# A change to a kernel

A Trainium2 kernel in raw Bass. Each change is traced through the code before it is run; then its result is given, and at the end why.

## The inputs

From the reference program:

~~~python
D_MODEL = 1024
BATCH = 1
SEQ = 256
DEPTH = 2
ATTN_HEADS = 4
HEAD_DIM = 64
ATTN_W = ATTN_HEADS * 2 * HEAD_DIM
ROT_DIM = HEAD_DIM // 4
ROPE_THETA = 500000.0
Q_BLOCK = 128
CONV_W = 512
CONV_K = 31
D_FF = ((int(math.ceil(8 * D_MODEL / 3)) + 255) // 256) * 256
N_BRANCH = 2
Q_OFF = 0
K_OFF = Q_OFF + ATTN_W
V_OFF = K_OFF + ATTN_W
C_OFF = V_OFF + ATTN_W
G_OFF = C_OFF + 2 * CONV_W
N_IN = G_OFF + N_BRANCH * D_MODEL
N_MOD = 6
DEPTH_2 = 1
POOL_WIDTH = D_MODEL // 2
POOL_WINDOWS = (2, 4, 8, 16)
POOL_GROUPS = len(POOL_WINDOWS)
POOL_GC = POOL_WIDTH // POOL_GROUPS
ATTN_HEADS_2 = (D_MODEL // 2) // HEAD_DIM
ATTN_WIDTH = ATTN_HEADS_2 * HEAD_DIM
MOBA_BLOCK = 256
MOBA_TOPK = 3
QUERY_CHUNK = 64
ROT_DIM_2 = HEAD_DIM // 4
IN_WIDTH = 2 * POOL_WIDTH + 4 * ATTN_WIDTH + N_BRANCH * D_MODEL
EPS = 1e-6
CHUNK = 64
D_MIX = D_MODEL
CONV_GROUPS = 8
CONV_GROUP_DIM = 64
W_CONV = CONV_GROUPS * CONV_GROUP_DIM
CONV_K_3 = 3
LRU_HEADS = 8
LRU_HEAD_DIM = 64
LRU_CONV_K = 4
def setup_inputs(seed=0):
    out = dict(first_inputs(seed))
    for name, value in second_inputs(seed + 1).items():
        if name != "x":
            out[name + "_2"] = value
    for name, value in third_inputs(seed + 2).items():
        if name != "x":
            out[name + "_3"] = value
    return out
def setup_inputs(seed=0):
    import zlib
    import numpy as np
    out = dict(_drawn_inputs(seed))
    spreads = {}
    factors = {'conv_ln_g': 3.943,
     'b_ada_2': 3.833,
     'norm_final_3': 8.089,
     'lru_ba_3': 18.063,
     'lru_bx_3': 3.463,
     'lambda_q2': 2.707,
     'subln_g': 5.196,
     'conv_ln_b': 6.854,
     'norm2_g': 2.85,
     'g_norm_2': 3.162,
     'pool_scale_2': 2.843}
    for name, (base, spread) in spreads.items():
        noise = np.random.default_rng([zlib.crc32(name.encode()), seed]).standard_normal(out[name].shape)
        drawn = base * np.exp(spread * noise) if base else spread * noise
        out[name] = __import__('jax').numpy.asarray(drawn.astype(out[name].dtype))
    for name, factor in factors.items():
        out[name] = (out[name] * factor).astype(out[name].dtype)
    return out
~~~

## The kernel

This version passes the check below. Parts that the changes do not touch are left out, as marked.

~~~python
import math
from contextlib import ExitStack
import concourse.bass as bass
from concourse import mybir
ALU = mybir.AluOpType
ACT = mybir.ActivationFunctionType
AX = mybir.AxisListType
F32 = mybir.dt.float32
F32R = mybir.dt.float32r
I32 = mybir.dt.int32
P = 128
D = 1024
KD = D // P
S = 256
T = S // P
W = 512
KW = W // P
NT = 512
# ... lines 19 to 26 left out
E = 8
# ... lines 28 to 35 left out
COL = {}
for _name, _rows in PARAM_ROWS:
    COL[_name] = sum(COL_ROWS for _, COL_ROWS in PARAM_ROWS[:len(COL)])
PARAM_TILES = -(-sum(_rows for _, _rows in PARAM_ROWS) // P)
def shape_constants():
    import numpy as np
    ident = np.eye(P, dtype=np.float32)
# ... lines 43 to 48 left out
    before = (np.arange(P)[:, None] < np.arange(P)[None, :]).astype(np.float32)
    iota = np.broadcast_to(np.arange(P, dtype=np.float32), (P, P))
# ... lines 51 to 63 left out
class Plan:
# ... lines 65 to 70 left out
        self.count = {"act": 0, "dve": 0}
# ... lines 72 to 80 left out
    def weight(self, src):
# ... lines 82 to 94 left out
def halves(src, width):
    rows = src.shape[1]
    h = rows // 2
    return [(slice(0, h * width), src[:, 0:h, :]), (slice(h * width, 2 * h * width), src[:, h:rows, :])]
def column_chunks(w, n0, rows=KD, r0=0):
    t = tiles(w)
    return [halves(t[:, k:k + 4, n0:n0 + NT], NT) for k in range(r0, r0 + rows, 4)]
def build(nc, a, out):
    plan = Plan()
    at3 = {}
# ... lines 105 to 151 left out
        at3[k] = len(plan.chunks)
# ... lines 153 to 257 left out
    PLACE = [n for n, entry in enumerate(plan.seq) if entry[0] == "w"]
    FIRST_PART = {}
    for n, (k, j) in enumerate(SLICES):
        FIRST_PART[k, j] = sum(2 if SLICES[m][1] in (2, 5) else 1 for m in range(n))
    UNSPLIT = sorted(plan.unsplit)
    def split_chunks(k):
        return k + 1 - sum(1 for m in UNSPLIT if m <= k)
    def freed_by_rests(n):
# ... lines 266 to 271 stand in the diff
        def sb(name, shape, dt=F32):
            return ctx.enter_context(nc.sbuf_tensor(name, shape, dt))
        sems = {}
        def sem(name):
            if name not in sems:
                sems[name] = ctx.enter_context(nc.semaphore(name))
            return sems[name]
        raw = sb("raw", [P, RAW, 2048])
# ... lines 280 to 282 left out
        xn = sb("xn", [P, T, D])
        hT = sb("hT", [P, KD, S])
        hTh = sb("hTh", [P, KD, S], F32R)
        hTl = sb("hTl", [P, KD, S], F32R)
        cst = sb("cst", [P, 6, P])
        ident, rot, tri, before, iota = (cst[:, i, :] for i in range(5))
        freq = cst[:, 5, 0:2]
        ones = sb("ones", [P, P])
        prm = sb("prm", [P, PARAM_TILES * P])
        trig = sb("trig", [P, 2, S])
        gbc = sb("gbc", [P, 2, D])
        aTh = sb("aTh", [P, 2, S], F32R)
# ... lines 295 to 298 left out
        aw = sb("aw", [P, 3072])
        oT = sb("oT", [P, KW, S])
        sm = sb("sm", [P, 288])
        pair = [ctx.enter_context(nc.psum_tensor(f"pair{i}", [P, 2, 512], F32)) for i in range(3)]
        tb = [ctx.enter_context(nc.psum_tensor(f"tb{i}", [P, 512], F32)) for i in range(2)]
# ... lines 304 to 311 left out
        ss, rstd = sm[:, 0:2], sm[:, 2:4]
# ... lines 313 to 325 left out
        tmp8 = sm[:, 88:120]
        lam4 = sm[0:1, 120:124]
        pos = sm[:, 128:144].rearrange("p (t e) -> p t e", t=T)
        comb = sm[:, 144:160].rearrange("p (t e) -> p t e", t=T)
        sel = sm[:, 160:176].rearrange("p (t e) -> p t e", t=T)
        lg = sm[:, 192:208].rearrange("p (t e) -> p t e", t=T)
        w8 = sm[:, 176:192].rearrange("p (t e) -> p t e", t=T)
        o8 = sm[:, 208:224].rearrange("p (t e) -> p t e", t=T)
        m2 = sm[:, 224:226]
        m1 = sm[:, 226:228]
# ... lines 336 to 341 stand in the diff
                self.eng, self.sem, self.n = eng, sem(name), 0
            def did(self, ins):
                self.n += 1
                ins.then_inc(self.sem, 1)
            def now(self):
                self.eng.wait_ge(self.sem, self.n)
        class At:
# ... lines 349 to 356 left out
            def count(self, d=0):
# ... lines 358 to 366 left out
        heads_done, rests_done, chunk_used = sem("heads_done"), sem("rests_done"), sem("chunk_used")
        job_done, evac = sem("job_done"), {"act": sem("evac_act"), "dve": sem("evac_dve")}
# ... lines 369 to 373 left out
        def col8(name, l):
            return pcol(name, 8 * l, 8)
        def jobs_done(name):
            n = plan.jobs[name][0]
            return sum(1 for m in plan.order[:n + 1] if not plan.jobs[m][2])
# ... lines 379 to 388 left out
        def over(ap, shape, axis):
            return ap.unsqueeze(axis).to_broadcast(shape)
# ... lines 391 to 407 left out
        G = gat[:, :, :].rearrange("p t n -> p (t n)")
        upu = G[:, 0:KW * (3 + S)].rearrange("p (g s) -> p g s", s=3 + S)
        lru_a = G[:, 1036:2060].rearrange("p (g s) -> p g s", s=S)
        lru_t = G[:, 2060:3084].rearrange("p (g s) -> p g s", s=S)
        aw4 = [aw[:, i * 1024:(i + 1) * 1024].rearrange("p (g s) -> p g s", s=S) for i in range(3)]
        kq = [qkv[:, i, :].rearrange("p (g s) -> p g s", s=S) for i in range(3)]
        praw = aw[:, 1024:1024 + PARAM_TILES * P].rearrange("p (c n) -> p c n", n=P)
# ... lines 415 to 425 stand in the diff
        FFN_SUMS = {(0, 2): ((0, 5, 0), (0, 5, 1)), (0, 4): ((1, 3),), (0, 5): ((1, 4),), (0, 7): ((1, 2, 0), (1, 2, 1)),
                    (0, 9): ((1, 0),), (0, 10): ((1, 1),),
                    (1, 4): ((1, 5, 0), (1, 5, 1)), (1, 5): ((2, 0),), (1, 7): ((2, 1),), (1, 8): ((2, 2, 0), (2, 2, 1))}
        def accumulator(n):
            k, j = SLICES[n]
            if (k, j) == (0, 3):
                return xn[:, 1, :]
# ... lines 433 to 445 left out
        def _(sp):
            sp.dma_start(praw, a["params"].rearrange("(c p) n -> p c n", p=P)).then_inc(sem("params_landed"), 16)
            sp.dma_start(cst[:, :, :], a["square"].rearrange("p (c n) -> p c n", n=P)).then_inc(sem("const_landed"), 16)
            def load(place, waited, landed_sem, parts, freed=rests_done):
                wait(sp, freed, waited)
                for part, src in parts:
# ... lines 452 to 454 left out
                    sp.dma_start(dst, src).then_inc(landed_sem, 16)
            for n, (_, _, parts) in enumerate(plan.seq):
                if n == 2:
                    sp.dma_start(x[:, :, :], a["x"][0].rearrange("(t p) n -> p t n", p=P)).then_inc(sem("x_landed"), 16)
# ... lines 459 to 467 left out
            def load_expert(it, e):
# ... lines 469 to 473 left out
                def dn(k, s):
                    c = At(MOE0 + k, it, PER)
                    load(c.place, c.placed(-RAW), landed[c.raw], [(slice(0, D), ed[:, bass.ds(e * KF + 2 * s, 1), :]),
                                                                  (slice(D, 2 * D), ed[:, bass.ds(e * KF + 2 * s + 1, 1), :])])
                gu(0, 0, 0)
                gu(1, 0, 1)
                for s in range(STEPS3 - 1):
# ... lines 481 to 486 stand in the diff
            sp.wait_ge(sem("windows_ready"), 1)
            more = sp.value_load(wins[0:1, 0:1], min_val=0, max_val=1)
            with sp.If(more):
                with sp.Fori(0, E) as e:
                    load_expert(e + E, e)
            for k in range(2):
                c = At(MOE0 + k)
                sp.wait_ge(rests_done, more * (E * PER) + (E * PER + freed_by_rests(c.place - RAW)))
                for j in range(2):
                    sp.dma_start(raw[:, c.raw, 8 * j:8 * j + 8], a["square"][:, 8 * j:8 * j + 8]).then_inc(landed[c.raw], 16)
        @block.gpsimd
        def _(pool):
            own = Ops(pool, "pool_own")
            pool.memset(ones[:, :], 1.0).then_inc(sem("ones_ready"), 1)
            own.did(pool.memset(upad[:, :, :], 0.0))
            own.now()
            pool.sem_inc(sem("pads_zero"), 1)
            for i, name in enumerate(("lambda_q1", "lambda_k1", "lambda_q2", "lambda_k2")):
                pool.dma_start(lamrow[:, i, :, 0:64], a[name].unsqueeze(0)).then_inc(sem("lambdas_landed"), 16)
            pool.dma_start(posi, a["positions"][0:1, :].to_broadcast([P, S])).then_inc(sem("positions_landed"), 16)
            def gate_bias(k, j):
                src = a["ada_b"][k:k + 1, :] if k < 2 else a["b_ada_2"][0:1, :]
                pool.dma_start(gbc[:, j // 3, :], src[:, j * D:(j + 1) * D].to_broadcast([P, D])).then_inc(sem(f"gate_bias{k}_{j}"), 16)
            gate_bias(0, 2)
# ... lines 511 to 516 stand in the diff
            gate_bias(2, 2)
            pool.dma_start(final_g, a["final_g"].unsqueeze(0).to_broadcast([P, D])).then_inc(sem("final_g_landed"), 16)
            pool.dma_start(angle, a["rows"][4:5, :].to_broadcast([P, S])).then_inc(sem("angle_landed"), 16)
            pool.wait_ge(sem("block_done"), 1)
            pool.wait_ge(htl_ready, plan.splits["norm4.11"])
            pool.dma_start(invcnt, a["rows"][0:4, :].unsqueeze(0).to_broadcast([P, 4, S])).then_inc(sem("pool_landed"), 16)
            pool.dma_start(wgrp, a["w_pool_grp_2"][0].rearrange("g c d -> c g d")).then_inc(sem("pool_landed"), 16)
            pool.wait_ge(job_done, jobs_done("pool"))
            pool.dma_start(gbc[:, 1, :], a["g_final_2"].unsqueeze(0).to_broadcast([P, D])).then_inc(sem("final_g_landed"), 16)
            pool.wait_ge(sem("block_done"), 2)
            pool.dma_start(gbc[:, 1, :], a["norm_final_3"].unsqueeze(0).to_broadcast([P, D])).then_inc(sem("final_g_landed"), 16)
            own.did(pool.memset(gbc[:, 0, :], 0.0))
            own.now()
            for l in range(2):
                if l == 1:
                    pool.wait_ge(job_done, jobs_done("lrui0"))
                for i, name in enumerate(("lru_wa_3", "lru_wx_3")):
                    src = a[name][l].rearrange("(g h) i j -> h i g j", h=2)
                    for h in range(2):
# ... lines 536 to 541 stand in the diff
        @block.scalar
        def _(act):
            own = Ops(act, "act_own")
            fed = [0]
            tally = {"squared": 0, "half": 0, "mean": 0, "scaled": 0}
            def make_head(c):
                act.wait_ge(landed[c.raw], c.landed())
                wait(act, chunk_used, c.count(-SPL))
                act.activation(head[:, c.split, :], raw[:, c.raw, :], ACT.Copy).then_inc(heads_done, 1)
# ... lines 551 to 555 left out
            def job(name):
                feed(last_chunk(name) + 1 + AHEAD)
                act.wait_ge(chunk_used, last_chunk(name) + 1)
                return bank(name)
            def split(name, lo, hi, toks=slice(0, S)):
                act.wait_ge(sem("hT_ready"), plan.splits[name])
                act.activation(hTh[:, lo:hi, toks], hT[:, lo:hi, toks], ACT.Copy).then_inc(hth_ready, 1)
            def split_attn(name, part):
                act.wait_ge(sem("hT_ready"), plan.splits[f"{name}.{part}"])
                act.activation((aTh, hTh)[part][:, 2 * part:2 * part + 2, :], hT[:, 2 * part:2 * part + 2, :], ACT.Copy).then_inc(hth_ready, 1)
            def square(src, col):
# ... lines 567 to 569 left out
                act.activation(out_, src, ACT.Square, scale=D ** -0.5, accum_out=col).then_inc(sem("squared"), 1)
# ... lines 571 to 589 left out
            def first_root(t):
                act.activation(rstd[:, t:t + 1], squares[:, t, 1:2], ACT.Sqrt, bias=first_mean[:, t:t + 1]).then_inc(sem("root"), 1)
# ... lines 592 to 650 left out
            def score_exps(k):
                act.wait_ge(job_done, jobs_done(f"score0.{k}"))
                act.activation(scores_of(k, 0), bank(f"score0.{k}")[:, :, :].rearrange("p r (g n) -> p (r g) n", n=P), ACT.Copy,
                               scale=0.125).then_inc(evac["act"], 1)
                for h, part in enumerate("ab"):
# ... lines 656 to 658 left out
                    act.activation(dst, bank(name)[:, :, :].rearrange("p r (g s) -> p r g s", s=S), ACT.Copy,
                                   scale=0.125).then_inc(evac["act"], 1)
# ... lines 661 to 717 left out
            def channel_silu(l):
                act.wait_ge(job_done, jobs_done(f"lnback{l}"))
                for g in range(KW):
                    ins = act.activation(hT[:, 4 + g, :], flat4(bank(f"lnback{l}"))[:, g, :], ACT.Silu,
                                         scale=pcol("conv_ln_g", 4 * l + g), bias=pcol("conv_ln_b", 4 * l + g))
# ... lines 723 to 827 left out
            for l in range(2):
# ... lines 829 to 832 left out
                for i, (name, bias) in enumerate((("lrur", "lru_ba_3"), ("lrui", "lru_bx_3"))):
                    act.wait_ge(job_done, jobs_done(f"{name}{l}"))
# ... lines 835 to 845 left out
                act.activation(lru_t, lru_t, ACT.Sqrt, scale=-1.0).then_inc(sem("b_root"), 1)
# ... lines 847 to 853 left out
                if l == 0:
                    ffn(*DENSE[2])
                    norm_of_ffn(7, *DENSE[2])
# ... lines 857 to 896 stand in the diff
        def _(dve):
            own = Ops(dve, "dve_own")
            did, now = own.did, own.now
# ... lines 900 to 903 left out
            def make_rest(c):
                dve.wait_ge(heads_done, c.heads())
                dve.tensor_tensor(rest[:, c.split, :], raw[:, c.raw, :], head[:, c.split, :].bitcast(F32),
                                  ALU.subtract).then_inc(rests_done, 1)
            def mod_chunk(n):
# ... lines 909 to 928 left out
                if q == 3:
                    dve.wait_ge(rests_done, freed_by_rests(n))
                    dve.sem_inc(sem("acc_ready"), 1)
# ... lines 932 to 964 left out
            def job(name):
                feed(last_chunk(name) + 1 + AHEAD)
                dve.wait_ge(chunk_used, last_chunk(name) + 1)
                return bank(name)
            def split_rest(name, lo, hi):
                dve.wait_ge(hth_ready, plan.splits[name])
                dve.tensor_tensor(hTl[:, lo:hi, :], hT[:, lo:hi, :], hTh[:, lo:hi, :].bitcast(F32),
                                  ALU.subtract).then_inc(htl_ready, 1)
            def rest_attn(name, part):
                ks = slice(2 * part, 2 * part + 2)
                dve.wait_ge(hth_ready, plan.splits[f"{name}.{part}"])
                dve.tensor_tensor((aTl, hTl)[part][:, ks, :], hT[:, ks, :], (aTh, hTh)[part][:, ks, :].bitcast(F32),
                                  ALU.subtract).then_inc(htl_ready, 1)
# ... lines 978 to 981 left out
            def scale_diagonal(t, squared=None):
# ... lines 983 to 997 left out
                dve.tensor_scalar(diag[:, t, :], ident, r, None, ALU.mult).then_inc(sem("diag_ready"), 1)
            def evac_turned(n, t, half, scale, shift):
                dve.wait_ge(sem("norm_turned"), 4 * n + 2 * t + half + 1)
                ps = bank(f"norm{n}.{t}")[:, half, :].rearrange("p (k s) -> p k s", s=P)
                toks, ks = slice(t * P, (t + 1) * P), slice(4 * half, 4 * half + 4)
                if shift is None:
                    dve.tensor_tensor(hT[:, ks, toks], ps, over(scale[:, ks], [P, 4, P], 2), ALU.mult).then_inc(sem("hT_ready"), 1)
# ... lines 1005 to 1011 left out
            def rest_turned(n, t, half):
                toks, ks = slice(t * P, (t + 1) * P), slice(4 * half, 4 * half + 4)
                dve.wait_ge(hth_ready, plan.splits[f"norm{n}.{t}{half}"])
                dve.tensor_tensor(hTl[:, ks, toks], hT[:, ks, toks], hTh[:, ks, toks].bitcast(F32), ALU.subtract).then_inc(htl_ready, 1)
                if half == 1:
                    dve.sem_inc(evac["dve"], 1)
            def add_half(y, t, j, gate, g):
                cols = slice(j * NT, (j + 1) * NT)
                rows = slice(0, T) if t is None else slice(t, t + 1)
# ... lines 1021 to 1034 left out
            def norm_of_product(n, name, gate, scale, shift, g=None, taken=((), ())):
# ... lines 1036 to 1043 left out
                dve.sem_inc(evac["dve"], 1)
# ... lines 1045 to 1048 left out
                dve.wait_ge(sem("tile0_done"), tally["tile0"])
                add_half(ps[:, 0:1, :], 0, 1, gate, g)
                for part in taken[1]:
                    mod_take(*part)
# ... lines 1053 to 1059 stand in the diff
                    rest_turned(n, 0, 0)
                dve.wait_ge(chunk_used, last_chunk(f"{name}.1") + 1)
                add_half(ps[:, 1:2, :], 1, 1, gate, g)
                dve.wait_ge(sem("half_changed"), tally["half"])
                dve.sem_inc(evac["dve"], 1)
                if n != 8:
                    rest_turned(n, 0, 1)
                else:
# ... lines 1068 to 1074 stand in the diff
                if n != 8:
                    rest_turned(n, 1, 0)
                    rest_turned(n, 1, 1)
                else:
                    dve.wait_ge(sem("hT_ready"), len(plan.splits) + 4)
                    dve.sem_inc(evac["dve"], 1)
# ... lines 1081 to 1091 left out
            def norm_of_ffn(n, k, steps, gate, scale, shift, g=None):
# ... lines 1093 to 1096 left out
                def add(t, j):
                    if (t, j) == (1, 1):
                        dve.wait_ge(chunk_used, at3[k] + 3 * steps)
# ... lines 1100 to 1113 left out
                dve.sem_inc(sem("ffn_read"), 1)
# ... lines 1115 to 1447 left out
            dve.sem_inc(sem("hT_ready"), 2)
# ... lines 1449 to 1452 left out
            dve.sem_inc(sem("hT_ready"), 1)
            dve.sem_inc(sem("hT_ready"), 1)
# ... lines 1455 to 1457 left out
            dve.sem_inc(sem("upu_zero"), 1)
            for l in range(2):
# ... lines 1460 to 1474 left out
                dve.sem_inc(sem("uc_ready"), 1)
# ... lines 1476 to 1500 left out
                dve.sem_inc(sem("b_square"), 1)
# ... lines 1502 to 1510 left out
                dve.sem_inc(sem("hT_ready"), 2)
# ... lines 1512 to 1516 left out
                dve.sem_inc(sem("hT_ready"), 1)
# ... lines 1518 to 1520 left out
                norm_of_product(6 + 2 * l, f"wout{3 + l}", None, col8("norm_ffn_3", l), None)
                if l == 0:
                    ffn(*DENSE[2])
                    norm_of_ffn(7, *DENSE[2], None, col8("norm_mix_3", 1), None)
            dve.wait_ge(sem("logits_done"), 1)
            for t in range(T):
# ... lines 1527 to 1533 stand in the diff
                did(dve.tensor_tensor(w8, lg, over(m, [P, T, E], 2), ALU.is_equal))
                now()
                did(dve.scalar_tensor_tensor(out=w8, in0=w8, scalar=-99.0, in1=over(i8, [P, T, E], 1), op0=ALU.mult, op1=ALU.add))
                now()
                did(dve.tensor_reduce(rstd, w8, AX.X, ALU.min))
                now()
                did(dve.tensor_tensor(pick, w8, over(rstd, [P, T, E], 2), ALU.is_equal))
                now()
# ... lines 1542 to 1565 stand in the diff
            now()
            did(dve.tensor_scalar(wins[0:1, 0:1], rstd[0:1, 0:1], float(P), None, ALU.is_gt))
# ... lines 1568 to 1597 stand in the diff
                gated_hidden(s0, 1, 0, EXPERT_BANKS)
# ... lines 1599 to 1627 stand in the diff
            dve.tensor_scalar(ss, ss, 1.0 / D, 1e-6, ALU.mult, ALU.add).then_inc(sem("last_mean_square"), 1)
            dve.wait_ge(sem("last_root"), 1)
            did(dve.reciprocal(rstd, rstd))
            now()
            dve.wait_ge(sem("final_g_landed"), 48)
            for t in range(T):
                ins = dve.scalar_tensor_tensor(out=xn[:, t, :], in0=x[:, t, :], scalar=rstd[:, t:t + 1], in1=gbc[:, 1, :],
# ... lines 1635 to 1637 left out
        def _(pe):
# ... lines 1639 to 1646 left out
            def linear(name, cols, turn=False, splits=(), k0=0, attn=None):
                for j in range(cols // NT):
# ... lines 1649 to 1652 left out
                    for ch in range(nch):
# ... lines 1654 to 1681 left out
                        ins.then_inc(chunk_used, 1)
            def linear_by_tiles(name, n, src, splits=(), sums=(), attn=None):
                free(name)
                ps, c0 = bank(name), plan.jobs[name][1]
                for t in range(T):
                    toks = slice(t * P, (t + 1) * P)
                    for ch in range(2):
# ... lines 1689 to 1696 left out
                        if t == 1:
                            ins.then_inc(chunk_used, 1)
# ... lines 1699 to 1704 left out
            def mod_sum(k, j, part=0):
# ... lines 1706 to 1708 left out
                if j in (2, 5):
                    pe.matmul(tb[mod_bank(k, j, part)][:, :], ones[:, :], acc[:, part * NT:(part + 1) * NT], start=True, stop=True).then_inc(sem("mod_summed"), 1)
# ... lines 1711 to 1760 left out
            def scores(k):
                pe.wait_ge(sem("roped"), 2 * k + 2)
                for name, q, gg in ((f"score0.{k}", 0, range(4)), (f"score1a.{k}", 1, (0, 1)), (f"score1b.{k}", 1, (2, 3))):
                    free(name)
                    L = P * (q + 1)
                    for i, g in enumerate(gg):
                        for r in range(2):
                            rows = slice(64 * r, 64 * r + 64)
# ... lines 1769 to 1781 left out
            def apply_scores(k):
# ... lines 1783 to 1792 left out
                for g in range(4):
                    for r in range(2):
                        rows = slice(64 * r, 64 * r + 64)
# ... lines 1796 to 1895 left out
            for l in range(2):
# ... lines 1897 to 1903 left out
                if l == 0:
                    pe.wait_ge(sem("mod_read"), 2)
                    pe.wait_ge(sem("lam_rows"), 1)
                    pe.matmul(tb[0][:, 0:2], ones[0:1, :], lam4[:, 0:2], start=True, stop=True).then_inc(sem("lam_spread"), 1)
# ... lines 1908 to 1945 left out
            ins.then_inc(job_done, 1)
# ... lines 1947 to 1952 left out
            for l in range(2):
# ... lines 1954 to 1957 left out
                for i, name in enumerate(("lrur", "lrui")):
# ... lines 1959 to 1961 left out
                    ins.then_inc(job_done, 1)
# ... lines 1963 to 1972 left out
            for t in range(T):
                for k in range(KD):
                    ins = pe.matmul(tb[1][:, E * t:E * t + E], hT[:, k, t * P:(t + 1) * P], wrt[:, k, :], start=k == 0, stop=k == KD - 1)
            ins.then_inc(sem("logits_done"), 1)
            pe.wait_ge(sem("chosen"), 1)
            pe.matmul(tb[1][:, 32:40], before, sel[:, 0, :], start=True, stop=True)
            pe.matmul(tb[1][:, 40:48], ones[:, :], sel[:, 0, :], start=True, stop=False)
            pe.matmul(tb[1][:, 40:48], before, sel[:, 1, :], start=False, stop=True)
# ... lines 1981 to 1994 stand in the diff
                for n in range(2):
                    for k in range(2):
                        wcols = slice(k * D + n * NT, k * D + (n + 1) * NT)
# ... lines 1998 to 2040 stand in the diff
          "lru_wa_3", "lru_wx_3", "w_out_3", "ffn_w_gate_3", "ffn_w_up_3", "ffn_w_down_3", "w_router_3",
          "moe_w_gate_3", "moe_w_up_3", "moe_w_down_3"]
def kernel(**inputs):
# ... lines 2044 to 2047 left out
    square, rows = shape_constants()
# ... lines 2049 to 2060 left out
~~~

## The check

Each version is built for the chip and then run in the instruction-level simulator with its race detector on. The run must end, and the outputs must be finite and agree with the reference within bounds. A version can fail by a data race, a semaphore race, a deadlock, NaN or inf, wrong values, a read of memory that it has not written, or a refusal by the build. The simulator fills memory that was never written with NaN and refuses most reads of bytes that still belong to an earlier tile.

## Change 1, to the kernel above

~~~diff
--- before.py
+++ after.py
@@ -266,6 +266,10 @@
         return n + 1 - sum(1 for m in UNSPLIT if PLACE[m] <= n)
     STEPS3 = F3 // FB
     PER = 3 * STEPS3
+    xslots = nc.dram_tensor("token_slots", ((2 * E + 1) * P, D), F32).ap()
+    yslots = nc.dram_tensor("product_slots", (2 * E * P, D), F32).ap()
+    xrows = xslots.rearrange("(i p) n -> p i n", p=P)
+    yrows = yslots.rearrange("(i p) n -> p i n", p=P)
     assert PER % RAW == 0 and PER % SPL == 0
     ctx = ExitStack()
     with ctx:
@@ -336,6 +340,9 @@
         osq, orms, eps5 = sm[:, 192:200], sm[:, 200:208], sm[:, 208:209]
         lnsum, lnvar, lnr, lnb = (sm[:, i:i + 2] for i in (210, 212, 214, 216))
         wins = sb("wins", [1, 1], I32)
+        row_of = sb("row_of", [P, 2 * T], I32)
+        rowf = sm[:, 120:124]
+        first8 = tmp8[:, 0:T * E].rearrange("p (t e) -> p t e", t=T)
         posi = aw[:, 0:S].bitcast(I32)
         class Ops:
             def __init__(self, eng, name):
@@ -415,11 +422,10 @@
         lamrow = xn[0:1, 0, 0:512].rearrange("p (a l n) -> p a l n", a=4, l=2)
         angle = aw[:, S:2 * S]
         ptok = aw[:, 0:256].rearrange("p (t n) -> p t n", t=T)
-        token_weight = aw[:, 256:256 + T]
-        slot_weight = aw[:, 260:261]
-        pslot = aTh[:, :, P:S]
-        y_hi, y_lo = hTh[:, :, P:S], hTl[:, :, P:S]
-        xe = G[:, 0:1024].rearrange("p (k s) -> p k s", s=P)
+        rows = G[:, 0:D]
+        y_out = G[:, D:2 * D]
+        gain = gbc[:, 0, :]
+        picked_y = [aw[:, 0:T * D].rearrange("p (t n) -> p t n", t=T), G[:, 2 * D:4 * D].rearrange("p (t n) -> p t n", t=T)]
         PADS = 30
         lam_init = [0.8 - 0.6 * math.exp(-0.3 * l) for l in range(2)]
         final_g = gat[:, 1, D:2 * D]
@@ -481,6 +487,10 @@
                     gu(2 + 3 * s, s + 1, 0)
                     gu(3 + 3 * s, s + 1, 1)
                     dn(4 + 3 * s, s)
+                    if s == STEPS3 // 2:
+                        sp.wait_ge(sem("rows_scattered"), 64)
+                        sp.wait_ge(sem("rows_turned"), it + 1)
+                        sp.dma_start(rows, xrows[:, bass.ds(it + 1, 1), :].rearrange("p i n -> p (i n)")).then_inc(sem("rows_landed"), 16)
                 dn(PER - 1, STEPS3 - 1)
             with sp.Fori(0, E) as e:
                 load_expert(e, e)
@@ -511,6 +521,9 @@
             gate_bias(0, 5)
             pool.wait_ge(evac["dve"], plan.jobs["norm1.1"][4])
             gate_bias(1, 2)
+            for i in range(2 * E + 1):
+                pool.wait_ge(chunk_used, at3[0] + 1 + i)
+                pool.dma_start(xrows[:, i, :].rearrange("p (c n) -> p c n", n=P), ones[:, :].unsqueeze(1).to_broadcast([P, KD, P])).then_inc(sem("slots_filled"), 16)
             pool.wait_ge(sem("ffn_read"), 1)
             gate_bias(1, 5)
             pool.wait_ge(evac["dve"], plan.jobs["norm3.1"][4])
@@ -536,6 +549,33 @@
                         pool.dma_start(wbd[64 * h:64 * h + 64, i, :, 64 * h:64 * h + 64], src[h]).then_inc(sem("lru_landed"), 16)
             pool.wait_ge(evac["dve"], plan.jobs["norm8.1"][4])
             pool.dma_start(wrt, a["w_router_3"][0].rearrange("(k p) e -> p k e", p=P)).then_inc(sem("router_landed"), 16)
+            pool.wait_ge(job_done, jobs_done("lrui1"))
+            pool.dma_start(gain, a["params"][COL["norm_ffn_3"] + KD:COL["norm_ffn_3"] + 2 * KD, :].rearrange("k n -> (k n)").unsqueeze(0).to_broadcast([P, D])).then_inc(sem("gain_landed"), 16)
+            pool.wait_ge(sem("slots_filled"), 16 * (2 * E + 1))
+            pool.wait_ge(sem("xn_ready"), 2)
+            pool.wait_ge(sem("row_numbers"), 1)
+            for n, (j, t) in enumerate(((0, 0), (1, 0), (0, 1), (1, 1))):
+                if n:
+                    pool.wait_ge(sem("rows_scattered"), 16 * n)
+                pool.indirect_dma_start(xslots, bass.IndirectOffsetOnAxis(row_of[:, T * j + t:T * j + t + 1], 0),
+                                        xn[:, t, :], None).then_inc(sem("rows_scattered"), 16)
+            def store(it):
+                pool.wait_ge(sem("y_taken"), it + 2)
+                pool.dma_start(yrows[:, bass.ds(it, 1), :].rearrange("p i n -> p (i n)"), y_out).then_inc(sem("y_stored"), 16)
+                pool.wait_ge(sem("y_stored"), it * 16 + 16)
+                pool.sem_inc(sem("y_free"), 1)
+            pool.sem_inc(sem("y_free"), 1)
+            with pool.Fori(0, E) as e:
+                store(e)
+            pool.wait_ge(sem("windows_ready"), 1)
+            more = pool.value_load(wins[0:1, 0:1], min_val=0, max_val=1)
+            with pool.If(more):
+                with pool.Fori(0, E) as e:
+                    store(e + E)
+            for t in range(T):
+                for j in range(2):
+                    pool.indirect_dma_start(picked_y[j][:, t, :], None, yslots,
+                                            bass.IndirectOffsetOnAxis(row_of[:, T * j + t:T * j + t + 1], 0)).then_inc(sem(f"y_picked{t}{j}"), 16)
             pool.wait_ge(sem("block_done"), 3)
             pool.dma_start(out[0].rearrange("(t p) n -> p t n", p=P), xn[:, :, :]).then_inc(sem("out_stored"), 16)
             pool.wait_ge(sem("out_stored"), 16)
@@ -857,40 +897,42 @@
             act.wait_ge(sem("gap_ready"), 1)
             act.activation(m2, m2, ACT.Exp).then_inc(sem("gap_exp"), 1)
             feed(MOE0 + 2)
-            def gathered_head(count):
-                act.wait_ge(sem("gathered"), count)
-                act.activation(hTh[:, :, 0:P], xe, ACT.Copy).then_inc(sem("xe_head"), 1)
-            def y_head(n):
-                act.activation(y_hi[:, 4 * n:4 * n + 4, :], pair[1][:, n, :].rearrange("p (k s) -> p k s", s=P), ACT.Copy,
-                               scale=slot_weight).then_inc(sem("y_head"), 1)
-            def expert(it, window):
+            def rows_head(count):
+                act.wait_ge(sem("rows_turned"), count)
+                for n in range(2):
+                    act.activation(hTh[:, 4 * n:4 * n + 4, 0:P], pair[2][:, n, :].rearrange("p (k s) -> p k s", s=P),
+                                   ACT.Copy).then_inc(sem("xe_head"), 1)
+            def take_y(n):
+                ins = act.activation(y_out[:, n * NT:(n + 1) * NT], pair[1][:, n, :], ACT.Copy)
+                if n == 0:
+                    own.did(ins)
+                else:
+                    ins.then_inc(sem("y_taken"), 1)
+            def expert(it):
                 s0 = it * STEPS3 + STEP0[3]
                 at = At(MOE0, it, PER)
                 make_head(at.next(2))
                 make_head(at.next(3))
-                act.wait_ge(sem("picks_turned"), it + 1)
-                act.activation(slot_weight, tb[1][:, 256:257], ACT.Copy)
-                act.activation(pslot, tb[1][:, 0:256].rearrange("p (t n) -> p t n", t=T), ACT.Copy).then_inc(sem("slots_ready"), 1)
                 silu_gate(at.next(1), s0, 1, 0, EXPERT_BANKS)
                 for s in range(STEPS3 - 1):
                     ffn_step(at.next(2 + 3 * s), s0 + s, 1, (s + 1) % 2, EXPERT_BANKS)
                 turned_head(s0 + (STEPS3 - 1), 1)
+                rows_head(it + 2)
                 make_head(at.next(PER + 1))
-                act.wait_ge(sem("slots_ready"), it + 1)
+                act.wait_ge(sem("y_free"), it + 1)
                 act.wait_ge(sem("y_half"), it + 1)
-                y_head(0)
-                gathered_head(it + (window + 2))
+                take_y(0)
                 act.wait_ge(chunk_used, at.next(PER - 1).count())
-                y_head(1)
-            gathered_head(1)
+                take_y(1)
+            rows_head(1)
+            act.sem_inc(sem("y_taken"), 1)
             with act.Fori(0, E) as e:
-                expert(e, 0)
+                expert(e)
             act.wait_ge(sem("windows_ready"), 1)
             more = act.value_load(wins[0:1, 0:1], min_val=0, max_val=1)
             with act.If(more):
-                gathered_head(E + 2)
                 with act.Fori(0, E) as e:
-                    expert(e + E, 1)
+                    expert(e + E)
             act.wait_ge(sem("last_mean_square"), 1)
             act.activation(rstd, ss, ACT.Sqrt).then_inc(sem("last_root"), 1)
         @block.vector
@@ -1053,7 +1095,9 @@
                 scale_diagonal(0, None if g is None else base + 6)
                 tally["squared"] += 4 * per
                 if n == 8:
-                    dve.tensor_scalar(xn[:, 0, :], x[:, 0, :], rstd[:, 0:1], None, ALU.mult).then_inc(sem("xn_ready"), 1)
+                    dve.wait_ge(sem("gain_landed"), 16)
+                    dve.scalar_tensor_tensor(out=xn[:, 0, :], in0=x[:, 0, :], scalar=rstd[:, 0:1], in1=gain,
+                                             op0=ALU.mult, op1=ALU.mult).then_inc(sem("xn_ready"), 1)
                 evac_turned(n, 0, 0, scale, shift)
                 evac_turned(n, 0, 1, scale, shift)
                 if n != 8:
@@ -1068,7 +1112,8 @@
                     dve.sem_inc(evac["dve"], 1)
                 scale_diagonal(1, None if g is None else base + 8)
                 if n == 8:
-                    dve.tensor_scalar(xn[:, 1, :], x[:, 1, :], rstd[:, 1:2], None, ALU.mult).then_inc(sem("xn_ready"), 1)
+                    dve.scalar_tensor_tensor(out=xn[:, 1, :], in0=x[:, 1, :], scalar=rstd[:, 1:2], in1=gain,
+                                             op0=ALU.mult, op1=ALU.mult).then_inc(sem("xn_ready"), 1)
                 feed(last_chunk(f"{name}.1") + 3)
                 evac_turned(n, 1, 0, scale, shift)
                 evac_turned(n, 1, 1, scale, shift)
@@ -1527,7 +1572,7 @@
                 did(dve.tensor_copy(lg[:, t, :], tb[1][:, 8 * t:8 * t + 8]))
             now()
             i8 = iota[:, 0:E]
-            picks = ((m1, sel), (m2, o8))
+            picks = ((m1, first8), (m2, o8))
             for n, (m, pick) in enumerate(picks):
                 did(dve.tensor_reduce(m, lg, AX.X, ALU.max))
                 now()
@@ -1542,24 +1587,12 @@
                 if n == 0:
                     did(dve.scalar_tensor_tensor(out=lg, in0=pick, scalar=-3.0e38, in1=lg, op0=ALU.mult, op1=ALU.add))
                     now()
+            did(dve.tensor_tensor(sel, first8, o8, ALU.add))
+            now()
+            dve.sem_inc(sem("chosen"), 1)
             did(dve.tensor_tensor(m2, m2, m1, ALU.subtract))
             now()
             dve.sem_inc(sem("gap_ready"), 1)
-            dve.wait_ge(sem("gap_exp"), 1)
-            did(dve.tensor_scalar(m1, m2, 1.0, None, ALU.add))
-            now()
-            did(dve.reciprocal(m1, m1))
-            now()
-            did(dve.tensor_tensor(m2, m2, m1, ALU.mult))
-            now()
-            for t in range(T):
-                did(dve.tensor_scalar(comb[:, t, :], sel[:, t, :], m1[:, t:t + 1], None, ALU.mult))
-            now()
-            for t in range(T):
-                did(dve.scalar_tensor_tensor(out=comb[:, t, :], in0=o8[:, t, :], scalar=m2[:, t:t + 1], in1=comb[:, t, :], op0=ALU.mult, op1=ALU.add))
-            did(dve.tensor_tensor(sel, sel, o8, ALU.add))
-            now()
-            dve.sem_inc(sem("chosen"), 1)
             dve.wait_ge(sem("ranks_done"), 1)
             did(dve.tensor_copy(pos.rearrange("p t e -> p (t e)"), tb[1][:, 32:48]))
             did(dve.tensor_reduce(rstd[:, 0:1], tb[1][:, 48:56], AX.X, ALU.max))
@@ -1568,30 +1601,36 @@
             now()
             dve.sem_inc(sem("windows_ready"), 1)
             feed(MOE0 + 2)
-            def pick(column):
-                for t in range(T):
-                    ins = dve.tensor_scalar(ptok[:, t, :], iota, column(128 + E * t), column(160 + E * t), ALU.is_equal, ALU.mult)
-                ins.then_inc(sem("picks_ready"), 1)
-            def y_rest(it, n):
-                ks = slice(4 * n, 4 * n + 4)
-                dve.wait_ge(sem("y_head"), it * 2 + (n + 1))
-                dve.scalar_tensor_tensor(out=y_lo[:, ks, :], in0=pair[1][:, n, :].rearrange("p (k s) -> p k s", s=P), scalar=slot_weight,
-                                         in1=y_hi[:, ks, :].bitcast(F32), op0=ALU.mult, op1=ALU.subtract).then_inc(sem("y_rest"), 1)
-            def gathered_rest(count, between=None):
-                dve.wait_ge(sem("gather_done"), count)
-                dve.tensor_tensor(xe, pair[2][:, :, :].rearrange("p b (k s) -> p (b k) s", s=P),
-                                  over(col8("norm_ffn_3", 1), [P, KD, P], 2), ALU.mult).then_inc(sem("gathered"), 1)
-                if between:
-                    between()
-                dve.wait_ge(sem("xe_head"), count)
-                dve.tensor_tensor(hTl[:, :, 0:P], xe, hTh[:, :, 0:P].bitcast(F32), ALU.subtract).then_inc(sem("xe_rest"), 1)
-            def expert(it, e, window):
+            def rows_rest(it):
+                for n in range(2):
+                    dve.wait_ge(sem("xe_head"), it * 2 + (n + 1))
+                    ks = slice(4 * n, 4 * n + 4)
+                    dve.tensor_tensor(hTl[:, ks, 0:P], pair[2][:, n, :].rearrange("p (k s) -> p k s", s=P), hTh[:, ks, 0:P].bitcast(F32),
+                                      ALU.subtract).then_inc(sem("xe_rest"), 1)
+            def row_numbers():
+                did(dve.tensor_scalar(w8, pos, P - 0.5, float((E - 1) * P), ALU.is_gt, ALU.mult))
+                now()
+                did(dve.tensor_tensor(w8, w8, pos, ALU.add))
+                now()
+                did(dve.scalar_tensor_tensor(out=w8, in0=over(i8, [P, T, E], 1), scalar=float(P), in1=w8, op0=ALU.mult, op1=ALU.add))
+                now()
+                for j, pick_ in enumerate((first8, o8)):
+                    did(dve.tensor_tensor(comb, w8, pick_, ALU.mult))
+                    now()
+                    did(dve.tensor_reduce(rowf[:, T * j:T * j + T], comb, AX.X, ALU.add))
+                    now()
+                did(dve.tensor_copy(row_of[:, :], rowf))
+                now()
+                dve.sem_inc(sem("row_numbers"), 1)
+                dve.wait_ge(sem("gap_exp"), 1)
+                did(dve.tensor_scalar(m1, m2, 1.0, None, ALU.add))
+                now()
+                did(dve.reciprocal(m1, m1))
+                now()
+                did(dve.tensor_tensor(m2, m2, m1, ALU.mult))
+                now()
+            def expert(it):
                 s0 = it * STEPS3 + STEP0[3]
-                for t in range(T):
-                    ins = dve.tensor_scalar(token_weight[:, t:t + 1], ones[:, 0:1], comb[:, t, bass.ds(e, 1)], None, ALU.mult)
-                ins.then_inc(sem("weights_ready"), 1)
-                dve.wait_ge(sem("picks_turned"), it + 1)
-                pick(lambda c: sm[:, bass.ds(e + (c + 1), 1)])
                 at = At(MOE0, it, PER)
                 make_rest(at.next(2))
                 make_rest(at.next(3))
@@ -1599,29 +1638,25 @@
                 for s in range(STEPS3 - 1):
                     ffn_step(at.next(2 + 3 * s), s0 + s, 1, (s + 1) % 2, EXPERT_BANKS)
                 turned_rest(s0 + (STEPS3 - 1), 1)
+                rows_rest(it + 1)
                 make_rest(at.next(PER + 1))
-                gathered_rest(it + (window + 2), lambda: y_rest(it, 0))
-                y_rest(it, 1)
-                for t in range(T):
-                    dve.wait_ge(sem("scattered"), it * 2 + (t + 1))
-                    dve.tensor_tensor(x[:, t, :], x[:, t, :], pair[2 - t][:, :, :].rearrange("p b n -> p (b n)"),
-                                      ALU.add).then_inc(sem("scatter_added"), 1)
-            pick(lambda c: sm[:, c:c + 1])
-            gathered_rest(1)
-            dve.sem_inc(sem("scatter_added"), 2)
+            for t in range(T):
+                ins = dve.tensor_scalar(ptok[:, t, :], iota, pos[:, t, 0:1], sel[:, t, 0:1], ALU.is_equal, ALU.mult)
+            ins.then_inc(sem("picks_ready"), 1)
+            row_numbers()
+            rows_rest(0)
             with dve.Fori(0, E) as e:
-                expert(e, e, 0)
+                expert(e)
             more = dve.value_load(wins[0:1, 0:1], min_val=0, max_val=1)
             with dve.If(more):
-                dve.wait_ge(sem("scatter_added"), 2 * E + 2)
-                dve.tensor_scalar(pos.rearrange("p t e -> p (t e)"), pos.rearrange("p t e -> p (t e)"), -float(P), None,
-                                  ALU.add).then_inc(sem("window_moved"), 1)
-                dve.wait_ge(sem("window_moved"), 1)
-                pick(lambda c: sm[:, c:c + 1])
-                gathered_rest(E + 2)
                 with dve.Fori(0, E) as e:
-                    expert(e + E, e, 1)
-            dve.wait_ge(sem("scatter_added"), more * (2 * E) + (2 * E + 2))
+                    expert(e + E)
+            for t in range(T):
+                for j, weight in enumerate((m1, m2)):
+                    dve.wait_ge(sem(f"y_picked{t}{j}"), 16)
+                    did(dve.scalar_tensor_tensor(out=x[:, t, :], in0=picked_y[j][:, t, :], scalar=weight[:, t:t + 1], in1=x[:, t, :],
+                                                 op0=ALU.mult, op1=ALU.add))
+                    now()
             for t in range(T):
                 did(dve.tensor_tensor_reduce(xn[:, t, :], x[:, t, :], x[:, t, :], 1.0, 0.0, ALU.mult, ALU.add, ss[:, t:t + 1]))
             now()
@@ -1981,14 +2016,17 @@
             pe.matmul(tb[1][:, 48:56], ones[:, :], sel[:, 0, :], start=True, stop=False)
             pe.matmul(tb[1][:, 48:56], ones[:, :], sel[:, 1, :], start=False, stop=True).then_inc(sem("ranks_done"), 1)
             pe.wait_ge(sem("xn_ready"), 2)
-            pe.wait_ge(sem("windows_ready"), 1)
-            def gather(count):
-                pe.wait_ge(sem("picks_ready"), count)
+            pe.wait_ge(sem("picks_ready"), 1)
+            for k in range(KD):
+                for t in range(T):
+                    ins = pe.matmul(pair[2][:, k // 4, (k % 4) * P:(k % 4 + 1) * P], xn[:, t, k * P:(k + 1) * P], ptok[:, t, :],
+                                    start=t == 0, stop=t == 1)
+            ins.then_inc(sem("rows_turned"), 1)
+            def turn_rows(it):
+                pe.wait_ge(sem("rows_landed"), it * 16)
                 for k in range(KD):
-                    for t in range(T):
-                        ins = pe.matmul(pair[2][:, k // 4, (k % 4) * P:(k % 4 + 1) * P], xn[:, t, k * P:(k + 1) * P], ptok[:, t, :],
-                                        start=t == 0, stop=t == 1)
-                ins.then_inc(sem("gather_done"), 1)
+                    ins = pe.transpose(pair[2][:, k // 4, (k % 4) * P:(k % 4 + 1) * P], rows[:, k * P:(k + 1) * P], ident)
+                ins.then_inc(sem("rows_turned"), 1)
             def expert_last_down(c, s):
                 pe.wait_ge(rests_done, c.placed())
                 pe.wait_ge(atl_ready, s + 1)
@@ -1998,43 +2036,26 @@
                         ins = three(pair[1][:, n, :], aTh[:, k, 0:P], aTl[:, k, 0:P], head[:, c.split, wcols],
                                     rest[:, c.split, wcols], False, k == 1)
                     ins.then_inc(chunk_used if n == 1 else sem("y_half"), 1)
-            def expert(it, window):
+            def expert(it):
                 s0 = it * STEPS3 + STEP0[3]
                 at = At(MOE0, it, PER)
-                pe.wait_ge(sem("xe_rest"), it + (window + 1))
+                pe.wait_ge(sem("xe_rest"), it * 2 + 1)
                 gate_up(at, s0, 0, (0,), 0, s0 - 1, EXPERT_BANKS)
-                pe.wait_ge(sem("weights_ready"), it + 1)
-                for t in range(T):
-                    pe.transpose(tb[1][:, t * P:(t + 1) * P], ptok[:, t, :], ident)
-                for t in range(T):
-                    ins = pe.matmul(tb[1][:, 256:257], ptok[:, t, :], token_weight[:, t:t + 1], start=t == 0, stop=t == T - 1)
-                ins.then_inc(sem("picks_turned"), 1)
+                pe.wait_ge(sem("xe_rest"), it * 2 + 2)
                 gate_up(at.next(1), s0, 1, (0,), 0, None, EXPERT_BANKS)
-                pe.wait_ge(sem("scatter_added"), it * 2 + 2)
+                pe.wait_ge(sem("y_taken"), it + 1)
                 for s in range(STEPS3 - 1):
                     ffn_step(at.next(2 + 3 * s), s0 + s, (0,), s == 0, (s + 1) % 2, 1, EXPERT_BANKS)
                 turn_hidden(s0 + (STEPS3 - 1), 1)
-                gather(it + (window + 2))
+                turn_rows(it + 1)
                 expert_last_down(at.next(PER - 1), s0 + (STEPS3 - 1))
-                pe.wait_ge(sem("gathered"), it + (window + 2))
-                for n in range(2):
-                    ks = slice(4 * n, 4 * n + 4)
-                    for t in range(T):
-                        pe.wait_ge(sem("y_head") if t == 0 else sem("y_rest"), it * 2 + (n + 1))
-                        pe.matmul(pair[2 - t][:, n, :], pslot[:, t, :], y_hi[:, ks, :], start=True, stop=False)
-                        pe.wait_ge(sem("y_rest"), it * 2 + (n + 1))
-                        ins = pe.matmul(pair[2 - t][:, n, :], pslot[:, t, :], y_lo[:, ks, :], start=False, stop=True)
-                        if n == 1:
-                            ins.then_inc(sem("scattered"), 1)
-            gather(1)
             with pe.Fori(0, E) as e:
-                expert(e, 0)
+                expert(e)
+            pe.wait_ge(sem("windows_ready"), 1)
             more = pe.value_load(wins[0:1, 0:1], min_val=0, max_val=1)
             with pe.If(more):
-                pe.wait_ge(sem("scatter_added"), 2 * E + 2)
-                gather(E + 2)
                 with pe.Fori(0, E) as e:
-                    expert(e + E, 1)
+                    expert(e + E)
 INPUTS = ["x", "positions", "ada_w", "ada_b", "w_in", "lambda_q1", "lambda_k1", "lambda_q2", "lambda_k2",
           "w_attn_o", "w_conv_o", "w_out", "w_ffn_in", "w_ffn_out", "final_g", "w_ada_2", "b_ada_2", "w_in_2",
           "w_pool_grp_2", "w_pool_up_2", "w_attn_up_2", "w_out_2", "g_final_2", "norm_final_3", "w_in_3",
~~~

### Trace

1. Hunks in order.
- DRAM scratch `xslots` (17·128 rows) and `yslots` (16·128 rows), with views `xrows` and `yrows`.
- `row_of` (int32 [P,4]), `rowf` = sm 120:124, `first8` = sm 88:104.
- `rows` = G 0:1024, `y_out` = G 1024:2048, `gain` = gbc[:,0,:]; `picked_y` in aw and G 2048:4096.
- SP: a load of `rows` in each expert trip.
- Pool: slot fills; then gain load, four scatters, `store` loops and four gathers, placed after the router load.
- ACT: `rows_head` and `take_y` replace `gathered_head` and `y_head`.
- DVE: norm 8 multiplies by `gain` after waiting on `gain_landed`.
- DVE routing: `first8`, earlier `chosen`, `row_numbers`, `rows_rest`; the scatter adds become a final weighted add.
- PE: one initial gather, then `turn_rows`; the scatter matmuls and the `windows_ready` wait before them go.

2. Row numbers. For pos < 128 the slot is e·128+pos. For pos = 128, w8 = 7·128+128 = 1024, so expert e lands at (8+e)·128+0. The largest is (8+7)·128+127 = 2047. `yslots` has 2048 rows and `xslots` 2176, so all indices fit. Trip 15 loads xrows index 16, which exists because of 2E+1.

3. Do the fills finish before the scatters? There are 17 fills of 16 each, and Pool waits `16 * (2 * E + 1)` = 272, the full sum. Each scatter waits for the one before (16, 32, 48), and SP waits 64 before its first `rows` load. The DRAM order holds.

4. The `rows` buffer. At it=0 SP waits `rows_turned` 1, given by PE's initial gather, and PE's `turn_rows(1)` waits `rows_landed` 16. At it=1 SP waits 2, given by that transpose. At it=7 SP waits 8 and PE waits 128. Only one load is in flight, so the full counts are sound.

5. pair[2]. The initial gather puts `rows_turned` at 1. `rows_head(1)` gives `xe_head` 1 and 2, and `rows_rest(0)` waits 1 and 2 and gives `xe_rest` 1 and 2. PE's trip 0 waits 1 and then 2. Trip 0's later `rows_head(2)` gives 3 and 4, matched by `rows_rest(1)`. `turn_rows(it+1)` comes after the trip's two `xe_rest` waits, so the prior reads of pair[2] are over.

6. y counts. ACT's initial inc makes `y_taken` 1 and Pool's makes `y_free` 1. At it=0 PE needs 1 and ACT needs `y_free` 1; `take_y(1)` gives 2; Pool's `store(0)` waits 2, stores, waits 16 and gives `y_free` 2, which trip 1 needs. In `take_y`, half 0 signals only `act_own`, while half 1 on the same engine signals `y_taken`. ScalarE is strict FIFO; whether completion of the second covers the first for the checker rests on that engine's order, and no failure is claimed.

7. PE lost its `windows_ready` wait before the gather. Can it overwrite tb[1] while DVE reads ranks? PE now waits `picks_ready` 1. DVE signals that after `dve.sem_inc(sem("windows_ready"), 1)`, which follows the tb[1] reads and `now()`. The order survives.

8. Norm 8's new operand: who loads `gain`, and can the load run in time? DVE, at tile 0:
 `dve.wait_ge(sem("gain_landed"), 16)`.
 The only increment is Pool's DMA. Pool issues in this order: `pool.wait_ge(evac["dve"], plan.jobs["norm8.1"][4])`, the `wrt` load, `pool.wait_ge(job_done, jobs_done("lrui1"))`, the `gain` load. A Pool wait blocks what follows it, so `gain` needs that DVE evacuation count.

9. What value is `plan.jobs["norm8.1"][4]`? The Plan lines are left out, so the meaning has to come from its printed uses. The evacuation increments that DVE makes in `norm_of_product(8, ...)` are, in order:
 - #1 `dve.sem_inc(evac["dve"], 1)` before `tile0_done`;
 - then the `gain_landed` wait and the tile 0 write of xn;
 - #2 after `half_changed`, past `add_half(ps[:, 1:2, :], 1, 1, gate, g)`;
 - #3 in the first `else` branch, for norm8.0;
 - #4 after `hT_ready` reaches `len(plan.splits) + 4`, for norm8.1.
 If the field counts through the job's own evacuation, Pool waits for #4. Could it instead be a smaller count, the one needed before the bank is reused, such as #1?

10. The passing code limits that. Pool uses the same field for norm1: it waits `plan.jobs["norm1.1"][4]` and then runs `gate_bias(1, 2)`, which overwrites gbc[:, 2 // 3] = gbc[:,0,:]. That buffer held `gate_bias(0, 2)`, the gate bias of the first product, whose addition ends only with `add_half(..., 1, 1, ...)`. A field equal to #1 would let the DMA overwrite the bias before tile 1's later half was added, so it must be at least #2. At norm 8, #2 already lies beyond the `gain_landed` wait. Both readings that survive give the same cycle.

11. Does anything else raise `evac_dve` by enough? All printed increments of `evac["dve"]` come from DVE itself. DVE is one in-order stream, stopped at the new wait, with only #1 of norm 8 issued. Pool therefore stays at the norm8.1 wait, `gain_landed` stays 0, and DVE stays at tile 0. The earlier code had no wait on Pool here: it wrote xn from x and rstd alone, so the router load could come after norm 8.

12. Is the `lrui1` wait the one that mattered? gbc[:,0,:] is zeroed by Pool just before the LRU weights land, so `wbd` probably lives there and `lrui1` ends its use. That condition is met long before norm 8. It shows that the load could legally be early, but the router's wait stands in front of it in Pool's stream.

13. Remaining places. `rowf` shares sm 120:124 with `lam4`, whose PE read belongs to the first block. Gathers into `picked_y` follow Pool's last store, whose completion is waited; aw's `ptok` was read by PE long before. The final adds wait on a semaphore per gather, 16 each. Scatter destinations are unique per (expert, rank).

14. Weighing. The counts in steps 3 to 6 balance, and step 7's removed wait is covered. The cycle of steps 8 to 11 is independent of schedule and comes before any scatter, store or gather of the new slots: DVE waits for `gain`, while Pool waits for a DVE evacuation that follows. The only unseen part is the Plan field, bounded by step 10. The forecast is a hang in norm 8, with DVE and Pool waiting on each other.

Verdict before the run: it deadlocks (chance of passing: 5 in 100).

### Result

The version deadlocked.

~~~text
DeadlockException: Deadlock detected!
simulate(): machine quiescent with 41 timeline(s) still parked — deadlock:
  core 0 I-14680: parked on SemWait { wait: SyncWait { sync_type: semaphore, id: 197, ant_name: Some("diag_ready"), wait_mode: sem_ge_imm, wait_value: Some(18), wait_reg: None }, receive_overhead_ns: 29 }
  core 0 I-16329: parked on SemWait { wait: SyncWait { sync_type: semaphore, id: 107, ant_name: Some("rests_done"), wait_mode: sem_ge_reg, wait_value: None, wait_reg: Some("SP_tmp_959") }, receive_overhead_ns: 0 }
  core 0 I-2004: parked on SemWait { wait: SyncWait { sync_type: semaphore, id: 111, ant_name: Some("evac_dve"), wait_mode: sem_ge_imm, wait_value: Some(51), wait_reg: None }, receive_overhead_ns: 8 }
  core 0 I-3497: parked on SemWait { wait: SyncWait { sync_type: semaphore, id: 176, ant_name: Some("half_changed"), wait_mode: sem_ge_imm, wait_value: Some(27), wait_reg: None }, receive_overhead_ns: 4 }
[cut]
~~~

## Trying a fix

Steps 8 to 11 found this cycle. The Pool wait for `evac_dve` 51 stands before the `gain` load, while DVE waits on `gain_landed` before `scale_diagonal(1)`, whose `diag_ready` 18 is missing; `half_changed` 27 also lies beyond. The cut list prints no `gain_landed` line.

~~~diff
--- before.py
+++ after.py
@@ -548,8 +548,8 @@
                     for h in range(2):
                         pool.dma_start(wbd[64 * h:64 * h + 64, i, :, 64 * h:64 * h + 64], src[h]).then_inc(sem("lru_landed"), 16)
+            pool.wait_ge(job_done, jobs_done("lrui1"))
+            pool.dma_start(gain, a["params"][COL["norm_ffn_3"] + KD:COL["norm_ffn_3"] + 2 * KD, :].rearrange("k n -> (k n)").unsqueeze(0).to_broadcast([P, D])).then_inc(sem("gain_landed"), 16)
             pool.wait_ge(evac["dve"], plan.jobs["norm8.1"][4])
             pool.dma_start(wrt, a["w_router_3"][0].rearrange("(k p) e -> p k e", p=P)).then_inc(sem("router_landed"), 16)
-            pool.wait_ge(job_done, jobs_done("lrui1"))
-            pool.dma_start(gain, a["params"][COL["norm_ffn_3"] + KD:COL["norm_ffn_3"] + 2 * KD, :].rearrange("k n -> (k n)").unsqueeze(0).to_broadcast([P, D])).then_inc(sem("gain_landed"), 16)
             pool.wait_ge(sem("slots_filled"), 16 * (2 * E + 1))
             pool.wait_ge(sem("xn_ready"), 2)
~~~

The `gain` load now needs only `lrui1`, which precedes norm 8, so DVE passes `gain_landed` and later raises `evac_dve` for the router load. No count changes. The buffer is likely free after `lrui1`, since the weights there are read by that job. The main risk is a fault hidden so far in the slot scatters, the `y_taken` order or the gathers, none of which had run; their printed counts balance. Chance of passing: 77 in 100.

The patched version passed the check.

The run confirms that moving the `gain` load cures the cycle in the simulator; the patched version was not run on a chip. No count or part of the change is given up. The load does not need "only `lrui1`": it also stands behind Pool's earlier waits, such as `block_done` 2. That the `evac_dve` 51 wait is Pool's, and that the buffer is free after `lrui1`, rest on left-out lines.

## Why change 1 failed

One engine's stream passes a wait only when it is met, so everything behind that wait is held too. The rule comes from the code's own in-order streams. Before the change norm 8 wrote `xn` from `x` and `rstd` alone, so no DVE wait there depended on Pool's late loads. A chip would hang too, since the semaphores form a real cycle.

The trace in hindsight. The forecast was right. Step 8 decided it, by noting that the `gain` load stands behind the norm8.1 wait in Pool's stream, and step 11 closed the cycle. Recounted: largest slot 7·128+896+255 = 2047, fills 17·16 = 272.

Steps 9 and 10 rested on the left-out `Plan` field, bounded by its norm1 use; the deadlock, and the pass once only the order of the two loads and their waits was changed, bear out that the count lies past the `gain_landed` wait. Step 12's place for `wbd` was a guess; the pass fits it but does not show where `wbd` lies. The scatters, stores and gathers of steps 3 to 6 and 13 were not reached in the failing run. They ran in the patched version, which passed with the counts as the trace had them; the second loop of eight trips runs only where `more` is 1, which no message shows.

To carry over. When a change makes an engine wait for a DMA, read every wait ahead of that DMA on its issuing engine, and check that none needs, directly or through another engine, a signal that the waiting engine gives only after the new wait.
